# A change to a kernel

A Trainium2 kernel in raw Bass. Each change is traced through the code before it is run; then its result is given, and at the end why.

## The inputs

From the reference program:

~~~python
D_MODEL = 1024
BATCH = 1
SEQ = 1024
DEPTH = 1
DEC_BATCH = 1
DEC_SEQ = 64
PAST_LEN = 512
CHUNK = 64
D_MIX = D_MODEL
D_CONV = D_MIX // 4
D_ATT = D_MIX // 2
D_SC = D_MIX - D_CONV - D_ATT
N_HEADS_B = 8
HEAD_DIM_B = D_ATT // N_HEADS_B
CONV_A_WIDTH = 31
CONV_C_WIDTH = 3
BAND_CHUNKS = 8
BAND_PAST = BAND_CHUNKS * CHUNK
REL_CLIP = 128
N_REL = 2 * REL_CLIP + 1
N_MEM = 256
N_HEADS_X = 4
HEAD_DIM_X = D_MODEL // N_HEADS_X
D_FF = 4 * D_MODEL
EPS = 1e-6
NEG = -1e30
IN_COLS = 2 * D_CONV + 3 * D_ATT + 3 * D_SC
SPLITS = (D_CONV, 2 * D_CONV, 2 * D_CONV + D_ATT, 2 * D_CONV + 2 * D_ATT, 2 * D_CONV + 3 * D_ATT,
          2 * D_CONV + 3 * D_ATT + D_SC, 2 * D_CONV + 3 * D_ATT + 2 * D_SC)
kernel_name = 'hybrid_streaming_encoder_step'
~~~

The reference program's inputs, by name, type and shape:

~~~text
x_prompt: float32 [1, 1024, 1024]
x_sample: float32 [1, 64, 1024]
cache_conv_a: float32 [1, 1, 30, 256]
cache_band_k: float32 [1, 1, 512, 8, 64]
cache_band_v: float32 [1, 1, 512, 8, 64]
cache_conv_c: float32 [1, 1, 2, 256]
cache_mem_k: float32 [1, 1, 256, 4, 256]
cache_mem_v: float32 [1, 1, 256, 4, 256]
mem_prompt: float32 [1, 256, 1024]
norm_mix: float32 [1, 1024]
w_in: float32 [1, 1024, 2816]
conv_a_w: float32 [1, 31, 256]
conv_a_b: float32 [1, 256]
ln_a_g: float32 [1, 256]
ln_a_b: float32 [1, 256]
q_norm: float32 [1, 64]
k_norm: float32 [1, 64]
rel_bias: float32 [1, 8, 257]
conv_c_w: float32 [1, 3, 256]
out_norm: float32 [1, 1024]
w_out: float32 [1, 1024, 1024]
norm_x: float32 [1, 1024]
norm_mem: float32 [1, 1024]
w_xq: float32 [1, 1024, 1024]
w_xk: float32 [1, 1024, 1024]
w_xv: float32 [1, 1024, 1024]
xq_norm: float32 [1, 256]
xk_norm: float32 [1, 256]
w_xo: float32 [1, 1024, 1024]
norm_ff: float32 [1, 1024]
w_up: float32 [1, 1024, 4096]
w_down: float32 [1, 4096, 1024]
~~~

## The kernel

This version passes the check below. Parts that the changes do not touch are left out, as marked.

~~~python
from contextlib import ExitStack
import numpy as np
import concourse.bass as bass
from concourse import mybir
F32 = mybir.dt.float32
F32R = mybir.dt.float32r
ACT = mybir.ActivationFunctionType
ALU = mybir.AluOpType
AX = mybir.AxisListType
P = 128
D = 1024
KT = D // P
SEQ, DEC = 1024, 64
NCH = 3
CH = 364
T = NCH * CH
TOK = SEQ + DEC
# ... lines 18 to 23 left out
BC = [(0, 384, (0, 1, 2)), (384, 768, (3, 4, 5)), (768, T, (6, 7, 8))]
# ... lines 25 to 35 left out
HC = 272
HT = 544
N_PAIR = 15
N_PROD = 7 * N_PAIR
IN_ORDER = [0, 2, 1, 3, 18, 20, 16, 19, 21, 17] + list(range(4, 16))
TAPS = {4: 4, 5: 3, 6: 3, 7: 5, 8: 3, 9: 3, 10: 6, 11: 5, 12: 4, 13: 5, 14: 6, 15: 5, 16: 5, 17: 5}
class Semaphores:
    def __init__(self, sem):
# ... lines 44 to 148 left out
        self.x_pv = sem("x_pv")
        self.x_ohi = sem("x_ohi")
        self.x_olo = sem("x_olo")
        self.o_pad = sem("o_pad")
        self.y1_in = sem("y1_in")
        self.y2_out = sem("y2_out")
        self.y2_in = sem("y2_in")
        self.w_inx0 = sem("w_inx0")
        self.w_inx1 = sem("w_inx1")
        self.t_x = sem("t_x")
        self.t_f = sem("t_f")
        self.t_hi = sem("t_hi")
        self.t_lo = sem("t_lo")
        self.sp_sum = sem("sp_sum")
        self.sp_hi = sem("sp_hi")
        self.sp_lo = sem("sp_lo")
        self.prod = sem("prod")
        self.p_copy = sem("p_copy")
        self.u_add = sem("u_add")
        self.u_rel = sem("u_rel")
        self.u_sq = sem("u_sq")
        self.h_sq = sem("h_sq")
        self.h_out0 = sem("h_out0")
# ... lines 172 to 177 stand in the diff
        self.d_lo = sem("d_lo")
# ... lines 179 to 184 stand in the diff
class CrossOperands:
    def __init__(self, Q, KV):
        self.Q, self.KV = Q, KV
def build(nc, xT, memT, slabs, params, rbrev, ctxa, ctxc, kcT, vc, mkcT, mvc,
          o_y, o_ca, o_cc, o_k, o_v, o_kc, o_vc, o_mk, o_mv):
    ctx = ExitStack()
    with ctx:
        base = (nc.sbuf_base + 31) // 32 * 32
        TB = 4 * T
        A0, B0, Y0, W0 = base, base + 16 * TB, base + 32 * TB, base + 40 * TB
        R0 = W0 + 3 * 8192
        def at(name, shape, dt, off):
            return nc.alloc_sbuf_tensor_at(name, shape, dt, offset=off, align_bytes=16)
        def sem(name):
            return ctx.enter_context(nc.semaphore(name))
        A = [at("A_hi", [P, KT * T], F32R, A0), at("A_lo", [P, KT * T], F32R, A0 + 8 * TB)]
        B = [at("B_hi", [P, KT * T], F32R, B0), at("B_lo", [P, KT * T], F32R, B0 + 8 * TB)]
        Y = at("Y", [P, KT * T], F32, Y0)
        RAW = at("w_raw", [P, 2, D], F32, W0)
        WH = at("w_hi", [P, 2, D], F32R, W0 + 8192)
        WL = at("w_lo", [P, 2, D], F32R, W0 + 16384)
        TT = at("square", [P, T], F32, R0)
        RSTD = at("rstd", [P, T], F32, R0 + TB)
# ... lines 208 to 257 left out
        PT = [[at(f"pt_{n}{r}", [P, 4, 256], F32R, W0 + 4096 * (2 * r + x)) for x, n in enumerate(("hi", "lo"))]
# ... lines 259 to 274 left out
        for h, (q0, kv0) in enumerate(((B0 + 2 * TB, B0 + 10 * TB), (A0 + 8 * TB, A0 + 12 * TB), (A0, A0 + 4 * TB))):
# ... lines 276 to 279 left out
        CX, XR = CX + CX[1:2], XR + XR[1:2]
        XPT = [at("xpt_hi", [P, 2, 512], F32R, W0 + 8192), at("xpt_lo", [P, 2, 512], F32R, W0 + 8192 + 4096)]
        XS = at("x_scores", [P, 2, 2, NMEM], F32, W0 + 16384)
        HID = TT
        TH = [at(f"t{i}_hi", [P, 4, HT], F32R, B0 + 2 * i * TB) for i in range(4)]
        TL = [at(f"t{i}_lo", [P, 4, HT], F32R, B0 + (8 + 2 * i) * TB) for i in range(4)]
        TF = [at(f"t{i}_raw", [P, 4, HT], F32, B0 + (8 + 2 * i) * TB) for i in range(4)]
        TX = {i: at(f"x1{i}_scaled", [P, 4, HT], F32, B0 + 2 * i * TB) for i in (1, 3)}
        WQ = [at("wq_hi", [P, 4, 512], F32R, W0 + 8192), at("wq_lo", [P, 4, 512], F32R, W0 + 16384)]
        RAWX = at("w_raw_x", [P, 2, D], F32, Y0)
        SW = at("w_sum", [P, 4, 512], F32, Y0 + 8192)
        TMP = at("prod_tmp", [P, 3, HT], F32, Y0 + 16384)
        HST = at("hid_stage", [P, 2, SEQ + DEC], F32, Y0 + 22912)
        HD = [B, A]
        HR = [at("hid_raw_b", [P, KT * T], F32, B0 + 8 * TB), at("hid_raw_a", [P, KT * T], F32, A0 + 8 * TB)]
        hid_d = nc.dram_tensor("hid_d", [32, P, TOK], F32, kind="Internal").ap()
        y2_d = nc.dram_tensor("y2_d", [KT, P, T], F32, kind="Internal").ap()
        def y(i):
            return Y[:, i * T:(i + 1) * T]
        Y4, Y5 = y(4), y(5)
        PS = ctx.enter_context(nc.psum_tensor("ps", [P, 8, 512], F32))
        s = Semaphores(sem)
        w_in = [s.w_in0, s.w_in1]
# ... lines 303 to 309 stand in the diff
            return PAR[:, _cols[name] + i:_cols[name] + i + 1]
        def ps_tile(par):
            return PS[:, 3 * par:3 * par + 3, 0:CH]
        def chunks(ap):
            return ap.rearrange("p (c n) -> p c n", n=CH)
        def act_split(e, sl, par, tile_needed):
            e.wait_ge(w_in[par], sl * 8 + (16 - 8 * par - 8 * S_IN // 2))
            e.wait_ge(s.tile_done, tile_needed)
            e.activation(WH[:, par], RAW[:, par], ACT.Copy).then_inc(s.w_hi, 1)
        def dve_split(e, sl, par):
            e.wait_ge(s.w_hi, sl + 1)
            e.tensor_tensor(WL[:, par], RAW[:, par], WH[:, par].bitcast(F32), ALU.subtract).then_inc(s.w_lo, 1)
        def act_split_mem(e, i, q):
            e.wait_ge((w_in if q < 2 else w_in_mem)[q % 2], i * 16 + 16)
            e.wait_ge(s.tile_done, i * 4 + (q - 1))
            e.activation(WH[:, q % 2], (RAW if q < 2 else RAWM)[:, q % 2], ACT.Copy).then_inc(s.w_hi, 1)
        def dve_split_mem(e, i, q):
            e.wait_ge(s.w_hi, i * 4 + (q + 1))
            e.tensor_tensor(WL[:, q % 2], (RAW if q < 2 else RAWM)[:, q % 2], WH[:, q % 2].bitcast(F32), ALU.subtract)\
                .then_inc(s.w_lo, 1)
        def act_split2(e, sl, par):
            e.wait_ge(w_in[par], 8 * (sl - par) + 16 - 8 * S_IN // 2)
            e.activation(W2[0][:, par], RAW2[:, par], ACT.Copy).then_inc(s.w_hi, 1)
# ... lines 333 to 335 left out
        def cache_lo(e, j):
            r = AT[j % 2]
            for n, (dst, src) in enumerate(((r.KC, RKC[:, :]), (r.VC, RVC[:, :, :]))):
# ... lines 339 to 356 left out
        def pe_part(e, par, wpar, X, ks, W=None, k0=0, woff=0, first=True, last=True, kwait=None):
            wh, wl = W or (WH, WL)
            for n, k in enumerate(ks):
# ... lines 360 to 362 left out
                for m, (wt, xt) in enumerate(((wh, X[0]), (wh, X[1]), (wl, X[0]))):
                    for c in range(NCH):
                        col = (k0 + k) * T + c * CH
                        ins = e.matmul(PS[:, 3 * par + c, 0:CH], wt[:, wpar, w], xt[:, col:col + CH],
# ... lines 367 to 369 left out
        def pe_tile(e, par, wpar, X, nk=KT, **more):
            pe_part(e, par, wpar, X, range(nk), **more)
# ... lines 372 to 379 left out
        def pe_stat(e, cnt, pairs, rhs, bc_seen):
# ... lines 381 to 384 left out
            for b, t0 in enumerate(BLK):
                for n, src in enumerate(pairs):
# ... lines 387 to 390 left out
        def pe_bcast(e, cnt, src, first_wait=None, chunks=(0, 1, 2)):
# ... lines 392 to 395 left out
            for c in chunks:
                lo, hi, blocks = BC[c]
# ... lines 398 to 405 left out
                for b in blocks:
                    ins = e.transpose(PS[:, bank, BLK[b] - lo:BLK[b] - lo + P], src(b), ID[:, :])
                ins.then_inc(s.bc_done, 1)
                cnt.bc += 1
        def act_bcast(e, cnt, dst):
            for c, (lo, hi, blocks) in enumerate(BC):
                bank = 6 if c == 1 else 7
                e.wait_ge(s.bc_done, cnt.bc + 1)
                e.activation(dst[:, lo:hi], PS[:, bank, 0:hi - lo], ACT.Copy).then_inc(s.bc_used, 1)
# ... lines 415 to 451 left out
        N_XU, N_XQ = 20, 12
        def xblocks(u):
            return 1 if u % 5 == 4 else 2
        def xexps(u):
            return 9 * (u // 5) + 2 * (u % 5)
        def xgroup(u):
            return 3 * (u // 5) + (u % 5) // 2, u % 5 in (1, 3, 4)
        X_SPLIT = {0: ((1, 0), (1, 1)), 1: ((1, 2),), 2: ((1, 3),), 3: ((2, 0),), 4: ((2, 1),), 5: ((2, 2),), 6: ((2, 3),),
                   10: ((3, 0), (3, 1)), 11: ((3, 2),), 12: ((3, 3),)}
        def pair_raw(p):
            return RAW if p % 2 == 0 else RAWX
        def pair_wait(e, p, half):
            if p % 2 == 0:
                e.wait_ge(w_in[half], 448 + 16 * (p // 2 + 1))
            else:
                e.wait_ge(w_inx[half], 16 * (p // 2 + 1))
        def left(p, i):
            raw = pair_raw(p)
            plain = {0: raw[:, 0, 0:512], 3: raw[:, 0, 512:1024], 6: raw[:, 1, 512:1024]}
            return plain[i] if i in plain else SW[:, {1: 0, 2: 1, 4: 2, 5: 3}[i]]
        def bank(p, i):
            return {1: 2, 5: 2, 3: 4}.get(i, 6 if p % 2 == 0 else 0)
        def ps_pair(b):
# ... lines 475 to 483 stand in the diff
            return HST[:, m, n * HT:(n + 1) * HT]
        K_AC, K_O = (6, 7, 0, 1), (2, 3, 4, 5)
        block = ctx.enter_context(nc.Block())
        N_STAT_X = 17
        @block.sync
        def _(sp):
            sp.dma_start(PAR[:, :], params).then_inc(s.params_in, 16)
            for par in range(2):
                sp.dma_start(MR[:, 4 * par:4 * par + 4], memT[4 * par:4 * par + 4].rearrange("k p n -> p k n"))\
                    .then_inc(mem_in[par], 16)
                sp.dma_start(RAW[:, par], slabs[par]).then_inc(w_in[par], 16)
            for par in range(2):
                sp.dma_start(RAWM[:, par], slabs[2 + par]).then_inc(w_in_mem[par], 16)
            with sp.Fori(1, S_IN // 4) as i:
                for q in range(4):
                    sp.wait_ge(s.w_lo, i * 4 + q - 3)
                    sp.dma_start((RAW if q < 2 else RAWM)[:, q % 2],
                                 slabs[bass.ds(i * 4 + q, 1)].rearrange("o p c -> p (o c)"))\
                        .then_inc((w_in if q < 2 else w_in_mem)[q % 2], 16)
            for par in range(2):
                sp.wait_ge(s.w_lo, S_IN + par - 3)
                sp.dma_start(RAW[:, par], slabs[S_IN + par]).then_inc(w_in[par], 16)
            def load(i, buf):
                for par in range(2):
                    sp.wait_ge(s.w_lo, i * 2 + par - 1)
                    sp.dma_start(buf[:, par], slabs[bass.ds(i * 2 + par, 1)].rearrange("o p c -> p (o c)"))\
                        .then_inc(w_in[par], 16)
            with sp.Fori(S_IN // 2 + 1, S_OUT // 2) as i:
                load(i, RAW)
            sp.wait_ge(s.pv_done, 27)
            load(S_OUT // 2, RAW2)
            sp.wait_ge(s.pv_done, N_U)
            load(S_OUT // 2 + 1, RAW)
            def load_kv(h):
                for n, src in enumerate((o_mk[2 * h:2 * h + 2].rearrange("k p n -> p k n"),
# ... lines 519 to 521 left out
                    sp.dma_start(XR[h][:, n].rearrange("p (k n) -> p k n", k=2), src).then_inc(xkv_in[h % 2], 16)
            with sp.Fori(S_OUT // 2 + 2, S_XQ // 2 + 1) as i:
                load(i, RAW)
            sp.wait_ge(s.mem_stored, 32)
            sp.wait_ge(s.tile_done, S_XQ)
            load_kv(0)
            with sp.Fori(S_XQ // 2 + 1, S_XO // 2) as i:
                load(i, RAW)
            sp.wait_ge(s.tile_done, S_XO)
            load_kv(1)
            sp.wait_ge(s.xkv_hi, 2)
            load_kv(2)
            sp.wait_ge(s.xkv_hi, 4)
            sp.wait_ge(s.x_pv, 6)
            load_kv(3)
            sp.wait_ge(s.x_pv, 9)
            load(S_XO // 2, RAW2)
            with sp.Fori(S_XO // 2 + 1, S_UP // 2 + 1) as i:
                load(i, RAW)
            for p in range(N_PAIR):
                if p == 0:
                    sp.wait_ge(s.w_lo, S_UP + 2)
                elif p == 1:
                    sp.wait_ge(s.t_lo, 16)
                    sp.wait_ge(s.y2_out, 16 * KT)
                else:
                    sp.wait_ge(s.sp_lo, 7 * (p - 1))
                for half in range(2):
                    sp.dma_start(pair_raw(p)[:, half], slabs[S_UP + 2 + 2 * p + half])\
                        .then_inc((w_in if p % 2 == 0 else w_inx)[half], 16)
            for d in range(32):
                if d < 2:
                    sp.wait_ge(s.sp_lo, N_PROD)
                else:
# ... lines 556 to 561 stand in the diff
                if k:
                    g.wait_ge(s.x_in, 16 * k)
                g.dma_start(y(k), xT[k]).then_inc(s.x_in, 16)
                if k == 0:
                    g.memset(ID[:, :], 0.0).then_inc(s.zero_ready, 1)
                    g.wait_ge(s.zero_ready, 1)
                    g.affine_select(out=ID[:, :], in_=ID[:, :], compare_op=ALU.not_equal, fill=1.0, base=0,
                                    pattern=[[-1, P]], channel_multiplier=1).then_inc(s.const_ready, 1)
                    g.memset(SEL[:, :], 0.0).then_inc(s.zero_ready, 1)
                    g.wait_ge(s.zero_ready, 2)
                    for n, (ap, value) in enumerate((
                            (ONE[:, :], 1.0), (SEL[0:64, 0:1], 1.0),
                            (SEL[64:128, 1:2], 1.0), (EPSC[:, :], EPS), (ACC[:, :], 0.0))):
                        g.wait_ge(s.const_ready, n + 1)
                        g.memset(ap, value).then_inc(s.const_ready, 1)
            g.wait_ge(s.mk_norm, 8)
            g.dma_start(o_mk.rearrange("k p n -> p k n"), KV[:, 0:8]).then_inc(s.mem_stored, 16)
            g.wait_ge(s.mv_cp, 4)
            g.dma_start(o_mv.rearrange("a p n -> p a n"), VMN[:, :, :]).then_inc(s.mem_stored, 16)
            g.wait_ge(s.stat_done, 3)
            g.dma_start(UE[:, :, CA + SEQ:2 * CA + SEQ], ctxa.rearrange("i p n -> p i n")).then_inc(s.ctx_in, 16)
            for i in range(2):
                g.wait_ge(s.sq_done, 8)
                g.wait_ge(s.a_lo, 8)
# ... lines 586 to 590 left out
            g.tensor_scalar(BX[:, :], BX[:, :], -1.0, 0.0, ALU.mult, ALU.add).then_inc(s.bx_done, 1)
# ... lines 592 to 630 left out
            for j in range(4):
                g.dma_start(o_v[j], QKV[8 + j][:, 512:TOK]).then_inc(s.kv_out, 16)
            g.wait_ge(s.rep_out, 16)
            for j in range(4):
# ... lines 635 to 643 left out
                g.dma_start(o_k[j], QKV[4 + j][:, 512:TOK]).then_inc(s.kv_out, 16)
# ... lines 645 to 654 left out
                    g.wait_ge(s.y1_out, 16 * k)
                g.dma_start(y1_d[k], y(k)).then_inc(s.y1_out, 16)
            g.wait_ge(s.xkv_lo, 2)
            g.wait_ge(s.xq_lo, 2)
            for u in sorted(X_SPLIT):
                for h, part in X_SPLIT[u]:
                    x_lo_part(g, h, part)
            g.wait_ge(s.xq_lo, 8)
            g.wait_ge(s.y1_out, 128)
            for k in range(KT):
                if k:
                    g.wait_ge(s.y1_in, 16 * k)
                g.dma_start(y(k), y1_d[k]).then_inc(s.y1_in, 16)
            for m in range(KT):
                g.wait_ge(s.tile_read, S_XO + m + 1)
                if m:
                    g.wait_ge(s.y2_out, 16 * m)
                g.dma_start(y2_d[m], y(m)).then_inc(s.y2_out, 16)
            for j in range(2):
                g.wait_ge(s.h_sq, j + 1)
                g.dma_start(hid_d[j], HID[:, 0:TOK]).then_inc(h_out[j], 16)
            def hid_store(p, half):
                g.wait_ge(s.u_sq, 4 * p + 3 + half)
# ... lines 678 to 685 stand in the diff
                elif q == 1:
# ... lines 687 to 717 stand in the diff
        def _(e):
            cnt = Count()
            e.wait_ge(s.params_in, 16)
            for half in range(2):
                e.wait_ge(mem_in[half], 16)
                for k in range(4 * half, 4 * half + 4):
                    e.activation(MX[0][:, k * NMEM:(k + 1) * NMEM], MR[:, k], ACT.Copy,
                                 scale=par_col("norm_mem", k)).then_inc(s.mem_hi, 1)
                e.wait_ge(w_in[half], 16)
                e.activation(WH[:, half], RAW[:, half], ACT.Copy).then_inc(s.w_hi, 1)
            e.activation(MSQ[:, :, :], MR[:, :, :], ACT.Square).then_inc(s.mem_sq, 1)
            def x_hi(k):
                e.wait_ge(s.x_in, k * 16 + 16)
                e.wait_ge(s.params_in, 16)
                e.activation(A[0][:, bass.ds(k * T, T)], Y[:, bass.ds(k * T, T)], ACT.Copy,
                             scale=PAR[:, bass.ds(k + _cols["norm_mix"], 1)]).then_inc(s.a_hi, 1)
            act_split_mem(e, 0, 2)
            e.wait_ge(s.stat_done, 1)
            e.wait_ge(s.const_ready, 6)
            e.activation(CKR[:, 0:2], PS[:, 6, 0:4:2], ACT.Sqrt, bias=EPSC[:, :], scale=1.0 / D)\
                .then_inc(s.stat_read, 1)
            cnt.stat += 1
            e.wait_ge(s.bc_done, 1)
# ... lines 741 to 1011 left out
            def xo_hi(q):
                h, g = divmod(q, 3)
                e.wait_ge(s.x_pv, q + 1)
                for d in range(2):
                    lo, c, w = (512 * g, 0, 512) if g < 2 else (SEQ, 64, 64)
                    col = (2 * h + d) * T + lo
# ... lines 1018 to 1051 left out
            def t_hi(k):
                for n, i in enumerate((0, 2, 1, 3)):
# ... lines 1054 to 1058 left out
            def prod_copy(q):
# ... lines 1060 to 1062 left out
                e.wait_ge(s.prod, q + 1)
                if p:
                    e.wait_ge(s.u_add, 3 * (p - 1) + (1, 2, 3)[i])
                e.activation(halves(TMP[:, i]), ps_pair(bank(p, i)), ACT.Copy).then_inc(s.p_copy, 1)
            def left_hi(q):
                p, i = divmod(q, 7)
                if q < 2:
                    e.wait_ge(s.tile_done, S_UP + 1)
                elif q < 4:
                    e.wait_ge(s.tile_done, S_UP + 2)
                else:
                    e.wait_ge(s.prod, q - 3)
                if i in (0, 3):
                    pair_wait(e, p, 0)
                elif i == 6:
                    pair_wait(e, p, 1)
                else:
                    e.wait_ge(s.sp_sum, 4 * p + {1: 1, 2: 2, 4: 3, 5: 4}[i])
                e.activation(WQ[0][:, q % 4], left(p, i), ACT.Copy).then_inc(s.sp_hi, 1)
            def hid_square(q):
                p, i = divmod(q, 7)
                if i < 3:
                    return
                e.wait_ge(s.u_rel, 4 * p + i - 2)
# ... lines 1087 to 1093 stand in the diff
                par = (d + 1) % 2
                e.wait_ge(w_in[par], 448 + 128 + 16 * (d // 2 + 1))
                if d < 2:
                    e.wait_ge(s.prod, N_PROD - 1 + d)
                else:
                    e.wait_ge(s.d_done, d - 1)
                e.activation(WH[:, par], RAW[:, par], ACT.Copy).then_inc(s.d_hi, 1)
            quad_scaled(0)
            quad_scaled(1)
            t_hi(0)
            quad_scaled(2)
            act_root(e, cnt, D)
            t_hi(1)
            quad_scaled(3)
            act_bcast(e, cnt, RSTD)
            t_hi(2)
            hidden_std(0)
            t_hi(3)
            left_hi(0)
            hidden_std(1)
            for q in range(1, N_PROD):
                if q >= 4:
                    prod_copy(q - 4)
                left_hi(q)
                if q >= 5:
                    hid_square(q - 5)
            for q in range(N_PROD - 5, N_PROD):
# ... lines 1121 to 1134 stand in the diff
                if KT + d < 32:
                    hid_hi(KT + d)
        @block.vector
        def _(e):
            cnt = Count()
            e.wait_ge(s.params_in, 16)
            for half in range(2):
                for k in range(4 * half, 4 * half + 4):
                    e.wait_ge(s.mem_hi, k + 1)
                    sl = slice(k * NMEM, (k + 1) * NMEM)
                    e.scalar_tensor_tensor(MX[1][:, sl], MR[:, k], par_col("norm_mem", k), MX[0][:, sl].bitcast(F32),
                                           ALU.mult, ALU.subtract).then_inc(s.mem_lo, 1)
                dve_split(e, half, half)
            e.wait_ge(s.mem_sq, 1)
            e.tensor_reduce(MSUM[:, :], MSQ[:, :, :].rearrange("p k n -> p n k"), AX.X, ALU.add).then_inc(s.mem_sum, 1)
            def x_lo(k):
                e.wait_ge(s.a_hi, k + 1)
                e.scalar_tensor_tensor(A[1][:, bass.ds(k * T, T)], Y[:, bass.ds(k * T, T)],
                                       PAR[:, bass.ds(k + _cols["norm_mix"], 1)],
                                       A[0][:, bass.ds(k * T, T)].bitcast(F32), ALU.mult, ALU.subtract)\
                    .then_inc(s.a_lo, 1)
            def add_sq(n):
                e.wait_ge(s.sq_done, n + 1)
                e.tensor_tensor(ACC[:, :], ACC[:, :], TT[:, :], ALU.add).then_inc(s.acc_done, 1)
# ... lines 1159 to 1189 left out
            def evac(i, dst):
                e.wait_ge(s.tile_done, S_IN + i + 1)
                e.wait_ge(s.bc_used, 4)
                e.tensor_tensor(chunks(dst), ps_tile(i % 2), chunks(RSTD[:, :]), ALU.mult).then_inc(s.tile_read, 1)
# ... lines 1194 to 1198 left out
            for i in (6, 7):
                e.memset(y(i)[:, TOK:T], 0.0).then_inc(s.pad_ready, 1)
# ... lines 1201 to 1216 left out
            def glu(i):
# ... lines 1218 to 1222 left out
                e.tensor_tensor(UE[:, i, 2 * CA + SEQ:UEW], y(2)[:, SEQ:TOK], y(3)[:, SEQ:TOK], ALU.mult)\
# ... lines 1224 to 1232 left out
            def conv_taps(n):
                for _ in range(n):
# ... lines 1235 to 1240 left out
                    if j == 0:
                        e.tensor_scalar(CAV[:, h], UE[:, h, j:j + CAW], w, par_col("conv_a_b", h), ALU.mult, ALU.add)\
                            .then_inc(s.conv_step, 1)
                    elif j < CA:
                        e.wait_ge(s.conv_step, tap[0] - 1)
                        e.scalar_tensor_tensor(CAV[:, h], UE[:, h, j:j + CAW], w, CAV[:, h], ALU.mult, ALU.add)\
                            .then_inc(s.conv_step, 1)
                    else:
# ... lines 1249 to 1252 left out
                        for lo, n_, src in ((0, SEQ, 0), (SEQ, DEC, SEQ + CA)):
                            e.scalar_tensor_tensor(y(h)[:, lo:lo + n_], UE[:, h, j + src:j + src + n_], w,
                                                   CAV[:, h, src:src + n_], ALU.mult, ALU.add)\
                                .then_inc(s.conv_step, 1)
                    tap[0] += 1
            def conv_c(i, out):
                for j in range(3):
# ... lines 1260 to 1266 left out
                    else:
                        e.wait_ge(s.c3_done, 3 * i + j)
                        e.scalar_tensor_tensor(out[:, 0:T - CC], src, w, out[:, 0:T - CC], ALU.mult, ALU.add)\
                            .then_inc(s.c3_done, 1)
            def group_sum(n):
                e.wait_ge(s.g_sq, 2 * n + 2)
                e.tensor_tensor(TT[:, :], TT[:, :], Y4, ALU.add).then_inc(s.g_sum, 1)
            for i in range(4, 22):
# ... lines 1275 to 1286 left out
                elif i in (5, 8):
# ... lines 1288 to 1292 left out
                    e.tensor_tensor(y(c)[:, 2 * CC + SEQ:T], a[:, SEQ:TOK], b[:, SEQ:TOK], ALU.mult)\
                        .then_inc(s.uc_done, 1)
                    conv_c(c, a)
                elif i in (6, 9):
# ... lines 1297 to 1303 left out
                    e.tensor_tensor(y(6 + c)[:, SEQ:TOK], b[:, SEQ:TOK], a[:, SEQ + CC:T - CC], ALU.mult)\
# ... lines 1305 to 1330 left out
                if i == 20:
# ... lines 1332 to 1338 left out
                    for h in range(2):
                        e.wait_ge(s.ya_sig, h + 1)
                        e.scalar_tensor_tensor(y(h), y(h), par_col("ln_a_b", h), SGM[h][:, :], ALU.add, ALU.mult)\
# ... lines 1342 to 1345 left out
            def heads_nrm(dst, gain, done, c):
                lo, hi, _ = BC[c]
                e.wait_ge(s.bc_done, cnt.bc + 1)
                e.scalar_tensor_tensor(dst[:, lo:hi], dst[:, lo:hi], gain, PS[:, 6 if c == 1 else 7, 0:hi - lo],
# ... lines 1350 to 1372 left out
            def biased(n):
# ... lines 1374 to 1379 left out
                for h in range(2):
                    m = 2 * (n % 2) + h
                    e.tensor_tensor_reduce(
                        out=SS[n % 2][:, h, 0:cols], in0=PS[:, 2 * h:2 * h + 2].rearrange("p a b -> p (a b)")[:, 0:cols],
                        in1=BIAS[j % 2][:, h, off:off + cols], scale=1.0, scalar=3e38, op0=ALU.add, op1=ALU.min,
# ... lines 1385 to 1404 left out
            for i in range(2, 6):
                e.memset(y(i)[:, TOK:T], 0.0).then_inc(s.pad_ready, 1)
            e.wait_ge(s.gq_ready, 2)
            def o_add(i):
                e.wait_ge(s.o_sq, i + 1)
                e.wait_ge(s.o_sum, i - 1)
                e.tensor_tensor(OS[0][:, :], OS[0][:, :], OS[1][:, :], ALU.add).then_inc(s.o_sum, 1)
# ... lines 1412 to 1418 left out
            def ya_norm(chunks):
                for c in chunks:
                    lo, hi, _ = BC[c]
                    e.wait_ge(s.bc_done, cnt.bc + 1)
                    for h in range(2):
                        ins = e.scalar_tensor_tensor(y(h)[:, lo:hi], y(h)[:, lo:hi], par_col("out_norm", h),
                                                     PS[:, 6 if c == 1 else 7, 0:hi - lo], ALU.mult, ALU.mult)
# ... lines 1426 to 1473 left out
            def residual(t0, i, par, norm, src_in, acc0):
# ... lines 1475 to 1477 left out
                ym = Y[:, bass.ds(m * T, T)]
                e.tensor_tensor(chunks(ym), ps_tile(par), chunks(ym), ALU.add).then_inc(s.tile_read, 1)
                e.wait_ge(s.a_hi, m + (acc0 + 1))
                e.wait_ge(s.tile_read, m + (t0 + 1))
                e.scalar_tensor_tensor(A[1][:, bass.ds(m * T, T)], ym, PAR[:, bass.ds(m + _cols[norm], 1)],
# ... lines 1483 to 1486 left out
                e.tensor_tensor(ACC[:, :], ACC[:, :], TT[:, :], ALU.add).then_inc(s.acc_done, 1)
# ... lines 1488 to 1494 left out
            def xevac(i):
# ... lines 1496 to 1499 left out
                e.tensor_tensor(chunks(y(i)), ps_tile(i % 2), chunks(RSTD[:, :]), ALU.mult).then_inc(s.tile_read, 1)
            def xq_nrm(h, chunks):
                e.wait_ge(s.xs_sq, 2 * h + 2)
                for c in chunks:
                    lo, hi, _ = BC[c]
# ... lines 1505 to 1507 left out
                    for k in range(2):
                        ins = e.scalar_tensor_tensor(y(2 * h + k)[:, lo:hi], y(2 * h + k)[:, lo:hi],
                                                     GQ[:, 1 + k:2 + k], PS[:, 6 if c == 1 else 7, 0:hi - lo],
# ... lines 1511 to 1513 left out
            def xmin(u):
# ... lines 1515 to 1519 left out
                e.tensor_reduce(MIN[:, m:m + nb], PS[:, u % 2, 0:nb * NMEM].rearrange("p (b k) -> p b k", k=NMEM),
                                AX.X, ALU.min).then_inc(s.x_min, 1)
# ... lines 1522 to 1535 left out
            for i in range(8):
# ... lines 1537 to 1540 left out
                if i % 2:
# ... lines 1542 to 1548 left out
                    e.tensor_tensor(XSQ[0][:, :], XSQ[0][:, :], XSQ[1][:, :], ALU.add).then_inc(s.xs_sum, 1)
# ... lines 1550 to 1562 left out
            def xo_lo(q):
                h, g = divmod(q, 3)
                for d in range(2):
                    lo, c, w = (512 * g, 0, 512) if g < 2 else (SEQ, 64, 64)
                    col = (2 * h + d) * T + lo
# ... lines 1568 to 1572 left out
            for u in range(N_XU):
# ... lines 1574 to 1586 left out
                if u == 8:
                    for X in B:
# ... lines 1589 to 1591 left out
                        e.memset(X[:, :].bitcast(F32).rearrange("p (k t) -> p k t", t=T)[:, :, TOK:T], 0.0)\
# ... lines 1593 to 1607 left out
            def relu_std(j):
# ... lines 1609 to 1611 left out
                e.scalar_tensor_tensor(chunks(HID[:, :]), ps_tile(j % 2), 0.0, chunks(RSTD[:, :]),
                                       ALU.max, ALU.mult).then_inc(s.tile_read, 1)
            def t_raw(k):
                lo, hi = slice(0, HT), slice(HT, 2 * HT)
                g1, g2 = par_col("norm_ff", k), par_col("norm_ff", k + 4)
                e.wait_ge(s.t_x, 2 * k + 1)
                e.scalar_tensor_tensor(TF[0][:, k], y(k)[:, hi], g1, TX[1][:, k], ALU.mult, ALU.subtract)\
                    .then_inc(s.t_f, 1)
                e.wait_ge(s.t_x, 2 * k + 2)
                e.scalar_tensor_tensor(TF[2][:, k], y(k + 4)[:, hi], g2, TX[3][:, k], ALU.mult, ALU.subtract)\
                    .then_inc(s.t_f, 1)
                e.wait_ge(s.t_f, 4 * k + 1)
                e.scalar_tensor_tensor(TF[1][:, k], y(k + 4)[:, hi], g2, TF[0][:, k], ALU.mult, ALU.subtract)\
                    .then_inc(s.t_f, 1)
                e.wait_ge(s.t_f, 4 * k + 3)
                e.scalar_tensor_tensor(TF[3][:, k], y(k + 4)[:, lo], g2, TF[1][:, k], ALU.mult, ALU.subtract)\
                    .then_inc(s.t_f, 1)
            def t_lo(k):
                for n, i in enumerate((0, 2, 1, 3)):
# ... lines 1631 to 1633 left out
            def left_sum(q):
# ... lines 1635 to 1637 left out
                if i == 1:
# ... lines 1639 to 1642 left out
                    e.tensor_tensor(SW[:, 0], a21, a22, ALU.add).then_inc(s.sp_sum, 1)
# ... lines 1644 to 1656 left out
            def combine(q):
# ... lines 1658 to 1664 left out
                if i < 6:
                    t = {3: 0, 4: 1, 5: 2}[i]
                    e.wait_ge(s.p_copy, 3 * p + t + 1)
                    e.tensor_tensor(halves(hid_half(i)), ps_pair(bank(p, i)), halves(TMP[:, t]), ALU.add)\
                        .then_inc(s.u_add, 1)
                else:
                    e.scalar_tensor_tensor(halves(hid_half(i)), ps_pair(bank(p, i)), 0.0, halves(RSTD[:, 0:HT]),
# ... lines 1672 to 1680 left out
            def hid_lo(t):
                q, k = divmod(t, KT)
                sl = slice(k * T, k * T + TOK)
                e.wait_ge(s.h_hi, t + 1)
                e.tensor_tensor(HD[q % 2][1][:, sl], HR[q % 2][:, sl], HD[q % 2][0][:, sl].bitcast(F32), ALU.subtract)\
                    .then_inc(s.h_lo, 1)
            def down_lo(d):
                par = (d + 1) % 2
                e.wait_ge(s.d_hi, d + 1)
                e.tensor_tensor(WL[:, par], RAW[:, par], WH[:, par].bitcast(F32), ALU.subtract).then_inc(s.d_lo, 1)
            t_raw(0)
            t_raw(1)
            t_lo(0)
            t_raw(2)
            dve_recip(e, cnt)
            cnt.bc += 3
            t_lo(1)
            t_raw(3)
            e.wait_ge(s.bc_used, cnt.used(cnt.bc))
            relu_std(0)
            t_lo(2)
            t_lo(3)
            left_sum(1)
            left_lo(0)
            relu_std(1)
            for q in range(1, N_PROD):
                if q >= 4:
                    combine(q - 4)
                if q + 1 < N_PROD:
                    left_sum(q + 1)
                left_lo(q)
# ... lines 1712 to 1740 stand in the diff
            e.wait_ge(s.const_ready, 6)
            def mem_tile(par, first=False):
                for k in range(KT):
                    if first:
                        e.wait_ge(s.mem_lo, k + 1)
                    for m, (wt, xt) in enumerate(((WH, MX[0]), (WH, MX[1]), (WL, MX[0]))):
                        ins = e.matmul(PS[:, 3 * par, 0:NMEM], wt[:, par, k * P:(k + 1) * P],
                                       xt[:, k * NMEM:(k + 1) * NMEM],
                                       start=(k == 0 and m == 0), stop=(k == KT - 1 and m == 2))
                ins.then_inc(s.tile_done, 1)
            e.wait_ge(s.w_lo, 1)
            mem_tile(0, first=True)
            e.wait_ge(s.mem_sum, 1)
            for b in range(2):
                ins = e.matmul(PS[:, 6, 2 * b:2 * b + 2], MSUM[:, b * P:(b + 1) * P], ONE[:, :], start=True, stop=True)
            ins.then_inc(s.stat_done, 1)
            cnt.stat += 1
            e.wait_ge(s.ck_rc, 1)
            for b in range(2):
                ins = e.transpose(PS[:, 7, b * P:(b + 1) * P], CKC[:, b:b + 1].to_broadcast([P, P]), ID[:, :])
            ins.then_inc(s.bc_done, 1)
            cnt.bc += 1
            e.wait_ge(s.w_lo, 2)
            mem_tile(1)
# ... lines 1765 to 1859 left out
            def scores(n):
# ... lines 1861 to 1869 left out
                q0 = P * b if b < 8 else TOK - P
# ... lines 1871 to 1875 left out
                for K, k0, w, bank in parts:
                    for m, (qx, kx) in enumerate(((0, 0), (1, 0), (0, 1))):
# ... lines 1878 to 1896 left out
            def values(n):
# ... lines 1898 to 1904 left out
                for kt in range(tiles):
# ... lines 1906 to 1908 left out
                    for m, (vx, px) in enumerate(((0, 0), (0, 1), (1, 0))):
# ... lines 1910 to 1937 left out
            for n in range(N_U):
# ... lines 1939 to 1953 left out
                if n in (27, 28):
# ... lines 1955 to 1957 left out
                    pe_bcast(e, cnt, crc, rc_wait(n_rc), chunks=(0, 1) if n == 27 else (2,))
# ... lines 1959 to 1994 left out
            for h in range(3):
                xq_tile(2 * h + 2)
                if h:
                    pe_bcast(e, cnt, crc, chunks=(2,))
# ... lines 1999 to 2001 left out
                pe_bcast(e, cnt, crc, rc_wait(n_rc), chunks=(0, 1))
            def xscores(u):
# ... lines 2004 to 2013 left out
                for b in range(xblocks(u)):
                    q0 = P * (2 * p + b) if p < 4 else TOK - P
                    steps = [(k, qx, kx) for k in range(2) for qx, kx in ((0, 0), (1, 0), (0, 1))]
                    for n, (k, qx, kx) in enumerate(steps):
# ... lines 2018 to 2031 left out
            def xvalues(q):
# ... lines 2033 to 2042 left out
                for d in range(2):
                    steps = [(k, vx, px) for k in range(2) for vx, px in ((0, 0), (0, 1), (1, 0))]
                    for n, (k, vx, px) in enumerate(steps):
# ... lines 2046 to 2053 left out
            pe_bcast(e, cnt, crc, chunks=(2,))
# ... lines 2055 to 2096 left out
            def right(i, x, k, c):
                if i in (0, 3, 5):
                    k0, n0 = {0: (0, 0), 3: (4, 0), 5: (4, 1)}[i]
                    col = (k0 + k) * T + n0 * HT + c * HC
                    return A[x][:, col:col + HC]
                t = {1: 0, 2: 1, 4: 2, 6: 3}[i]
                return (TH, TL)[x][t][:, k, c * HC:(c + 1) * HC]
            def product(q):
# ... lines 2105 to 2126 left out
                elif i == 5:
                    e.wait_ge(s.p_copy, 3 * p + 2)
                else:
                    e.wait_ge(s.u_add, 3 * p + 2)
                b = bank(p, i)
                for k in range(4):
                    if p == 0 and i in (1, 2, 4, 6):
                        e.wait_ge(s.t_lo, 4 * k + {1: 1, 4: 2, 2: 3, 6: 4}[i])
                    for m, (wx, xx) in enumerate(((0, 0), (0, 1), (1, 0))):
                        for c in range(2):
                            ins = e.matmul(PS[:, b + c, 0:HC], WQ[wx][:, q % 4, k * P:(k + 1) * P], right(i, xx, k, c),
                                           start=(i in (0, 1, 3) and k == 0 and m == 0),
                                           stop=(k == 3 and m == 2), skip_group_check=(i in (2, 4, 5, 6)))
                ins.then_inc(s.prod, 1)
            for q in range(N_PROD):
                product(q)
            def down(d):
                q, m = divmod(d, KT)
                par = (d + 1) % 2
                X = HD[q % 2]
                e.wait_ge(s.d_lo, d + 1)
                if d == 0:
                    e.wait_ge(s.u_add, 3 * N_PAIR)
                elif d == 1:
# ... lines 2151 to 2165 stand in the diff
_OUTS = {"o_y": (KT, P, T), "o_ca": (2, 2, P, CA), "o_cc": (2, 2, P, CC), "o_k": (4, P, 576), "o_v": (4, P, 576),
         "o_kc": (4, P, 448), "o_vc": (448, 512), "o_mk": (KT, P, NMEM), "o_mv": (2, P, D)}
def layout(inp):
    f = lambda n: np.asarray(inp[n])
    xT = np.zeros((D, T), np.float32)
    xT[:, :SEQ] = f("x_prompt")[0].T
    xT[:, SEQ:TOK] = f("x_sample")[0].T
    def k1024(w):
        return w.reshape(KT, P, -1, P).transpose(2, 1, 0, 3).reshape(-1, P, D)
    down = f("w_down")[0]
    slabs = np.concatenate([k1024(f("w_xk")[0]), k1024(f("w_xv")[0]), k1024(f("w_in")[0])[IN_ORDER],
                            k1024(f("w_out")[0]), k1024(f("w_xq")[0]), k1024(f("w_xo")[0]), k1024(f("w_up")[0])]
                           + [k1024(down[q * D:(q + 1) * D]) for q in range(4)])
    def cols(v):
        return v.reshape(-1, P).T
    par = np.concatenate([
        cols(f("norm_mix")[0]), cols(f("norm_x")[0]), cols(f("norm_ff")[0]), cols(f("norm_mem")[0]),
        cols(f("out_norm")[0]), cols(f("ln_a_g")[0]), cols(f("ln_a_b")[0]), cols(f("conv_a_b")[0]),
        cols(f("conv_a_w")[0]), cols(f("conv_c_w")[0]), cols(np.tile(f("q_norm")[0], 2)),
        cols(np.tile(f("k_norm")[0], 2)), cols(f("xq_norm")[0]), cols(f("xk_norm")[0])], axis=1)
    a = {
        "xT": xT.reshape(KT, P, T), "memT": f("mem_prompt")[0].T.reshape(KT, P, NMEM), "slabs": slabs, "params": par,
        "rbrev": f("rel_bias")[0][:, ::-1],
        "ctxa": f("cache_conv_a")[0, 0].T.reshape(2, P, CA), "ctxc": f("cache_conv_c")[0, 0].T.reshape(2, P, CC),
# ... lines 2190 to 2194 left out
def returned(o):
    yT = o["o_y"].reshape(D, T)
# ... lines 2197 to 2202 left out
    return tuple(c(x) for x in (
        yT[:, :SEQ].T[None], yT[:, SEQ:TOK].T[None], ca[0][None, None], band(kn[:512]), band(vn[:512]), cc[0][None, None],
# ... lines 2205 to 2216 left out
~~~

## The check

Each version is built for the chip and then run in the instruction-level simulator with its race detector on. The run must end, and the outputs must be finite and agree with the reference within bounds. A version can fail by a data race, a semaphore race, a deadlock, NaN or inf, wrong values, a read of memory that it has not written, or a refusal by the build. The simulator fills memory that was never written with NaN and refuses most reads of bytes that still belong to an earlier tile.

## Change 1, to the kernel above

~~~diff
--- before.py
+++ after.py
@@ -172,6 +172,8 @@
         self.h_out1 = sem("h_out1")
         self.h_in0 = sem("h_in0")
         self.h_in1 = sem("h_in1")
+        self.h_in2 = sem("h_in2")
+        self.h_in3 = sem("h_in3")
         self.h_hi = sem("h_hi")
         self.h_lo = sem("h_lo")
         self.d_hi = sem("d_hi")
@@ -179,6 +181,11 @@
         self.d_done = sem("d_done")
         self.d_read = sem("d_read")
         self.stored = sem("stored")
+        self.d_piece = sem("d_piece")
+        self.d_piece_read = sem("d_piece_read")
+        self.piece_out0 = sem("piece_out0")
+        self.piece_out1 = sem("piece_out1")
+        self.piece_out2 = sem("piece_out2")
 class BandOperands:
     def __init__(self, Q, K, V, KC, VC):
         self.Q, self.K, self.V, self.KC, self.VC = Q, K, V, KC, VC
@@ -303,7 +310,9 @@
         w_in_mem = [s.w_in_mem0, s.w_in_mem1]
         w_inx = [s.w_inx0, s.w_inx1]
         h_out = [s.h_out0, s.h_out1]
-        h_in = [s.h_in0, s.h_in1]
+        h_in = [s.h_in0, s.h_in1, s.h_in2, s.h_in3]
+        piece_out = [s.piece_out0, s.piece_out1, s.piece_out2]
+        PIECES = ((0, CH), (CH, 2 * CH), (2 * CH, TOK))
         mem_in = [s.mem_in0, s.mem_in1]
         xkv_in = [s.xkv_in0, s.xkv_in1]
         def par_col(name, i=0):
@@ -475,9 +484,6 @@
             return PS[:, b:b + 2, 0:HC]
         def halves(ap):
             return ap.rearrange("p (c n) -> p c n", n=HC)
-        def ps_down(d):
-            b = 4 * (d % 2)
-            return PS[:, b:b + 4, 0:HC]
         QUAD = {3: (0, 0), 4: (1, 1), 5: (0, 1), 6: (1, 0)}
         def hid_half(i):
             m, n = QUAD[i]
@@ -556,6 +562,11 @@
                     sp.wait_ge(s.d_lo, d - 1)
                 par = (d + 1) % 2
                 sp.dma_start(RAW[:, par], slabs[S_DN + d]).then_inc(w_in[par], 16)
+            for c, (lo, hi) in enumerate(PIECES):
+                sp.wait_ge(s.d_piece_read, c + 1)
+                sp.dma_start(o_y[KT - 1][:, lo:hi], y(KT - 1)[:, lo:hi]).then_inc(piece_out[c], 16)
+            for c in range(NCH):
+                sp.wait_ge(piece_out[c], 16)
         @block.gpsimd
         def _(g):
             for k in range(KT):
@@ -678,8 +689,8 @@
                 g.dma_start(hid_d[2 * p + 2 + half], HST[:, half]).then_inc(h_out[half], 16)
             def hid_load(t):
                 q, k = divmod(t, KT)
-                if t >= 2:
-                    g.wait_ge(h_in[t % 2], 16 * (t // 2))
+                if t >= 4:
+                    g.wait_ge(h_in[t % 4], 16 * (t // 4))
                 g.wait_ge(h_out[t % 2], 16 * (t // 2 + 1))
                 if q == 0:
                     g.wait_ge(s.prod, 7 * (N_PAIR - 1) + (2, 3, 5, 7)[k // 2])
@@ -687,31 +698,34 @@
                     g.wait_ge(s.prod, N_PROD)
                 else:
                     g.wait_ge(s.d_done, 8 * (q - 1))
-                g.dma_start(HR[q % 2][:, k * T:k * T + TOK], hid_d[t]).then_inc(h_in[t % 2], 16)
+                g.dma_start(HR[q % 2][:, k * T:k * T + TOK], hid_d[t]).then_inc(h_in[t % 4], 16)
             for p in range(N_PAIR - 1):
                 hid_store(p, 0)
                 hid_store(p, 1)
-            for t in range(4):
+            for t in range(6):
                 hid_load(t)
             hid_store(N_PAIR - 1, 0)
-            hid_load(4)
-            hid_load(5)
             hid_load(6)
             hid_load(7)
             hid_store(N_PAIR - 1, 1)
-            for m in range(KT):
+            def y2_load(m):
                 if m == 0:
                     g.wait_ge(s.h_out0, 16 * 16)
                     g.wait_ge(s.h_out1, 16 * 16)
                 else:
                     g.wait_ge(s.y2_in, 16 * m)
                 g.dma_start(y(m), y2_d[m]).then_inc(s.y2_in, 16)
-            for t in range(KT, 32):
+            y2_load(0)
+            y2_load(1)
+            for m in range(2, KT):
+                y2_load(m)
+                hid_load(KT + m - 2)
+            for t in range(2 * KT - 2, 32):
                 hid_load(t)
-            for m in range(KT):
+            for m in range(KT - 1):
                 g.wait_ge(s.d_read, 24 + m + 1)
                 g.dma_start(o_y[m], y(m)).then_inc(s.stored, 16)
-            g.wait_ge(s.stored, 128)
+            g.wait_ge(s.stored, 16 * (KT - 1))
             for q, v in ((s.state_out, 96), (s.mem_stored, 32), (s.cache_out, 32), (s.kv_out, 128)):
                 g.wait_ge(q, v)
         @block.scalar
@@ -1087,7 +1101,7 @@
                 e.activation(hid_half(i), hid_half(i), ACT.Square).then_inc(s.u_sq, 1)
             def hid_hi(t):
                 q, k = divmod(t, KT)
-                e.wait_ge(h_in[t % 2], 16 * (t // 2 + 1))
+                e.wait_ge(h_in[t % 4], 16 * (t // 4 + 1))
                 e.activation(HD[q % 2][0][:, k * T:k * T + TOK], HR[q % 2][:, k * T:k * T + TOK], ACT.Copy)\
                     .then_inc(s.h_hi, 1)
             def down_hi(d):
@@ -1121,14 +1135,20 @@
                 if q > N_PROD - 5:
                     prod_copy(q)
                 hid_square(q)
-                if q == N_PROD - 4:
+                i = q % 7
+                if i == 3:
                     hid_hi(0)
                     hid_hi(1)
-                if q == N_PROD - 2:
+                if i == 4:
                     down_hi(0)
+                    hid_hi(2)
+                if i == 5:
+                    hid_hi(3)
+                    hid_hi(4)
+            hid_hi(5)
             down_hi(1)
-            for t in range(2, KT):
-                hid_hi(t)
+            hid_hi(6)
+            hid_hi(7)
             for d in range(32):
                 if d + 2 < 32:
                     down_hi(d + 2)
@@ -1712,29 +1732,38 @@
                 if q >= 4:
                     relu(q - 4)
             for q in range(N_PROD - 4, N_PROD):
+                i = q % 7
+                if i == 5:
+                    hid_lo(0)
+                    hid_lo(1)
+                    down_lo(0)
+                if i == 6:
+                    hid_lo(2)
+                    hid_lo(3)
                 combine(q)
                 relu(q)
-                if q == N_PROD - 4:
-                    hid_lo(0)
-                    hid_lo(1)
-                if q == N_PROD - 2:
-                    down_lo(0)
+            hid_lo(4)
+            hid_lo(5)
             down_lo(1)
-            for t in range(2, KT):
-                hid_lo(t)
-            for d in range(32):
+            hid_lo(6)
+            hid_lo(7)
+            for d in range(31):
                 m = d % KT
                 e.wait_ge(s.d_done, d + 1)
                 if d < KT:
                     e.wait_ge(s.y2_in, 16 * (m + 1))
                 else:
                     e.wait_ge(s.d_read, d - KT + 1)
-                ym = halves(y(m)[:, 0:TOK])
-                e.tensor_tensor(ym, ps_down(d), ym, ALU.add).then_inc(s.d_read, 1)
+                e.tensor_tensor(chunks(y(m)), ps_tile(d % 2), chunks(y(m)), ALU.add).then_inc(s.d_read, 1)
                 if d + 2 < 32:
                     down_lo(d + 2)
                 if KT + d < 32:
                     hid_lo(KT + d)
+            e.wait_ge(s.d_read, 24)
+            for c, (lo, hi) in enumerate(PIECES):
+                e.wait_ge(s.d_piece, c + 1)
+                e.tensor_tensor(y(KT - 1)[:, lo:hi], PS[:, 3 + c, 0:hi - lo], y(KT - 1)[:, lo:hi], ALU.add)\
+                    .then_inc(s.d_piece_read, 1)
         @block.tensor
         def _(e):
             cnt = Count()
@@ -2151,15 +2180,25 @@
                     e.wait_ge(s.u_rel, 4 * N_PAIR)
                 else:
                     e.wait_ge(s.d_read, d - 1)
-                for k in range(KT):
-                    if m == 0:
-                        e.wait_ge(s.h_lo, 8 * q + k + 1)
-                    for n, (wt, xt) in enumerate(((WH, X[0]), (WH, X[1]), (WL, X[0]))):
-                        for c in range(4):
-                            ins = e.matmul(PS[:, 4 * (d % 2) + c, 0:HC], wt[:, par, k * P:(k + 1) * P],
-                                           xt[:, k * T + c * HC:k * T + (c + 1) * HC],
-                                           start=(k == 0 and n == 0), stop=(k == KT - 1 and n == 2))
-                ins.then_inc(s.d_done, 1)
+                if d < 31:
+                    for k in range(KT):
+                        if m == 0:
+                            e.wait_ge(s.h_lo, 8 * q + k + 1)
+                        for n, (wt, xt) in enumerate(((WH, X[0]), (WH, X[1]), (WL, X[0]))):
+                            for c in range(NCH):
+                                lo, hi = PIECES[c]
+                                ins = e.matmul(PS[:, 3 * (d % 2) + c, 0:hi - lo], wt[:, par, k * P:(k + 1) * P],
+                                               xt[:, k * T + lo:k * T + hi],
+                                               start=(k == 0 and n == 0), stop=(k == KT - 1 and n == 2))
+                    ins.then_inc(s.d_done, 1)
+                else:
+                    for c, (lo, hi) in enumerate(PIECES):
+                        for k in range(KT):
+                            for n, (wt, xt) in enumerate(((WH, X[0]), (WH, X[1]), (WL, X[0]))):
+                                ins = e.matmul(PS[:, 3 + c, 0:hi - lo], wt[:, par, k * P:(k + 1) * P],
+                                               xt[:, k * T + lo:k * T + hi],
+                                               start=(k == 0 and n == 0), stop=(k == KT - 1 and n == 2))
+                        ins.then_inc(s.d_piece, 1)
             for d in range(32):
                 down(d)
 _INS = ["xT", "memT", "slabs", "params", "rbrev", "ctxa", "ctxc", "kcT", "vc", "mkcT", "mvc"]
~~~

### Trace

1. Hunks in order.
- New semaphores `h_in2`, `h_in3`, `d_piece`, `d_piece_read`, `piece_out0..2`.
- `h_in` has four entries. `PIECES` = (0,364), (364,728), (728,1088).
- `ps_down` is removed.
- Sync stores `o_y[7]` in three pieces.
- `hid_load` uses `t % 4`. GpSimd reorders hid loads, hid stores and y2 loads, and stores only m < 7.
- `hid_hi` uses `t % 4`. The tail order of `hid_hi`/`down_hi` on ScalarE is new.
- VectorE: new tail order; 31 adds through `ps_tile(d % 2)` and `chunks(y(m))`; three piece adds.
- TensorE: `down(d)` writes banks `3 * (d % 2) + c` with widths 364, 364, 360; d = 31 goes piece by piece into banks 3..5.

2. `h_in`. t=0..3 each use their own semaphore and ScalarE waits for 16. t=4 waits `h_in0 >= 16` before issue, and `hid_hi(4)` waits 32. t=31 waits `h_in3 >= 112`, and `hid_hi(31)` waits 128. Only one DMA is in flight per semaphore, and `hid_load` is called in rising t (0..5, 6, 7, 8..13, 14..31). No wait can be met by the wrong load.

3. `h_out` waits with loads running ahead. `hid_load(t)` waits `h_out[t % 2] >= 16 * (t // 2 + 1)`. For t ≤ 7 that is at most 64, long passed. For t=30, 31 it is 256, which `y2_load(0)` has already waited for. `hid_store` waits `u_sq`.

4. Deadlock in the tail, with p = 14 and q = 100..104 on ScalarE (i = 2..6).
- Loads 0,1 need `prod >= 100`, loads 2,3 need 101, loads 4,5 need 103, loads 6,7 need 105.
- `hid_store(14, 0)` needs `u_sq >= 59`, given by `hid_square` at i=5. That comes before `hid_hi(3)` and `hid_hi(4)`.
- `hid_store(14, 1)` needs `u_sq >= 60` at i=6, before `hid_hi(5)`.
- ScalarE at i=3 runs `hid_square(101)`, then `hid_hi(0)`, `hid_hi(1)`; loads 0..5 depend only on `prod`.
- VectorE at q=103 runs `hid_lo(0)`, `hid_lo(1)` and `down_lo(0)` (needs `d_hi >= 1`, given at ScalarE i=4 after `u_rel >= 58`, from `relu(102)`, earlier on VectorE).
- At q=104, `hid_lo(3)` needs `h_hi >= 4`, given after `hid_square(103)`, which needs `relu(103)`, already issued.
- `down_hi(0)` needs `prod >= 104` and the slab, loaded after `sp_lo >= 105`; all `left_lo` precede the tail.
- The products 101..104 are released by `u_add`/`p_copy` of i ≤ 4 in the printed waits (`p_copy >= 44`, `u_add >= 44`), i.e. `combine(102)`, ahead of the moved calls. `prod_copy(q)` of lines left out is not visible in full.
No cycle forms. `h_hi` and `h_lo` still count in order 0..7, and `d_hi`, `d_lo` in order 0, 1.

5. `hid_hi(t)` overwrites B_hi block t, which aliases `TH[t // 2]` (2·TB each). It runs after its load, which waited `prod` for the product that reads that `TH`/`TL` (i = 1, 2, 4, 6 give counts 100, 101, 103, 105). The wait chain closes this.

6. y2 loads interleaved with hid loads 8..13. These wait `prod >= 105`, already met. `y2_load(0)` waits both `h_out >= 256`, so HST in Y is drained, and `u_sq = 60` implies `combine`, TMP and SW are finished. Loads 16+ wait `d_done >= 8 * (q - 1)`; load 24..31 waits 16, which is below the new final count of 31.

7. PSUM banks under the new mapping. Even d uses 0..2, odd d uses 3..5. `down(0)` waits `u_add >= 45`; the products of p=14 use banks 6,7, 2,3 and 4,5. Is bank 2 free? i=5 (bank 2,3) is read by `combine` i=5, the 45th `u_add`. Banks 0,1 belong to odd p, long read. `down(1)` writes 3..5 after `u_rel >= 60`, so `combine` i=3 and i=5 are done. For d ≥ 2, `d_read >= d - 1` covers the read of tile d−2. For d=31, `d_read >= 30` covers d=29, the last reader of 3..5. Each piece add reads bank 3+c while TensorE writes bank 4+c, a different bank.

8. The third chunk. `ps_tile(par)` is `PS[:, 3 * par:3 * par + 3, 0:CH]`, so the add reads columns 0:364 of banks 2 and 5. `down` writes only `0:hi - lo` = 0:360 there. Who wrote columns 360:364? `pe_part` writes `PS[:, 3 * par + c, 0:CH]` for both parities in the earlier projections, last in the two `hidden_std` tiles read by `relu_std`. PS is one tensor, so the bytes are written. The Trainium skill, "PSUM — Partial Sum Buffer", states that a `first_mm` matmul clears only the bits and that unwritten bytes of the region keep their old data, readable by VectorE. The products write 0:272 and leave 360:364 alone.

9. Are those stale values finite? They are w_up tiles times A's pad columns 1088:1092. `relu_std` reads the same columns through `ps_tile` and multiplies by RSTD. A's pad comes from `y(m)` over the full T in `residual`, which starts from zero-padded `xT`. B's pad is zeroed at `u == 8`. So the values are finite, and the write is ordered by `tile_done` long before.

10. The y side. `chunks(y(m))` now covers 1088:1092. `y2_load` writes the full `y(m)` from `y2_d[m]`, itself stored at full T. The add waits `y2_in >= 16 * (m + 1)`. The pad gains stale finite values; `returned` takes `yT[:, :SEQ]` and `yT[:, SEQ:TOK]` only, so they are dropped.

11. y(7). Adds at d = 7, 15, 23 give `d_read` 8, 16, 24. `e.wait_ge(s.d_read, 24)` orders the piece adds after d=23. The pieces are disjoint column ranges. `d_piece` increments sit on the last matmul of each piece, and matmuls complete in order per the Trainium skill, "TensorE: Matmul & The Clock Gate". X for d=31 is A, complete since `h_lo >= 32` at d=24; weights by `d_lo >= 32`, from `down_lo(31)` at d=29. `down_hi(31)` needs `d_done >= 30`, which is reached.

12. Stores. GpSimd m = 0..6 waits `d_read >= 25..31`; the final count is 31, and `stored` reaches 112. Sync waits `d_piece_read >= c + 1` and has one semaphore per DMA. Columns 1088:1092 of `o_y[7]` are never written. `_OUTS` gives `o_y` width T, but the printed `returned` slices stop at TOK, so those columns do not enter the compared outputs.

13. Build. Matmul widths ≤ 512 and even, one bank each, every group opens with `start`. The piece add has one PSUM input. Seven more semaphores against the 256 on the core, of which some are reserved; the total cannot be counted, as most of the class is left out, but its roughly 140 lines leave room.

14. Weighing. No race, cycle or miscount shows in the printed lines. The riskiest new access is the read of PSUM columns 360:364 of banks 2 and 5, closed by the earlier `e.matmul(PS[:, 3 * par + c, 0:CH], ...)` in `pe_part`, with the result confined to pad columns. Next is the unwritten pad of `o_y[7]`, closed by the slices in `returned`. The version is expected to pass.

Verdict before the run: it passes the check (chance of passing: 77 in 100).

### Result

The version passed the check. It also gave the right result on a Trainium2 chip.

## Why change 1 passed

A near version read memory that it had not written, or went out of bounds:

~~~text
RuntimeError: Attempt to read data for sbuf tensor B_hi_51 (id: 8) accessed memory that's potentially conflicting with
  - t0_hi_164 (line 204, 
~~~

From that version to this one:

~~~diff
--- before.py
+++ after.py
@@ -2187,14 +2187,15 @@
                         for n, (wt, xt) in enumerate(((WH, X[0]), (WH, X[1]), (WL, X[0]))):
                             for c in range(NCH):
-                                ins = e.matmul(PS[:, 3 * (d % 2) + c, 0:CH], wt[:, par, k * P:(k + 1) * P],
-                                               xt[:, k * T + c * CH:k * T + (c + 1) * CH],
+                                lo, hi = PIECES[c]
+                                ins = e.matmul(PS[:, 3 * (d % 2) + c, 0:hi - lo], wt[:, par, k * P:(k + 1) * P],
+                                               xt[:, k * T + lo:k * T + hi],
                                                start=(k == 0 and n == 0), stop=(k == KT - 1 and n == 2))
                     ins.then_inc(s.d_done, 1)
                 else:
-                    for c in range(NCH):
+                    for c, (lo, hi) in enumerate(PIECES):
                         for k in range(KT):
                             for n, (wt, xt) in enumerate(((WH, X[0]), (WH, X[1]), (WL, X[0]))):
-                                ins = e.matmul(PS[:, 3 + c, 0:CH], wt[:, par, k * P:(k + 1) * P],
-                                               xt[:, k * T + c * CH:k * T + (c + 1) * CH],
+                                ins = e.matmul(PS[:, 3 + c, 0:hi - lo], wt[:, par, k * P:(k + 1) * P],
+                                               xt[:, k * T + lo:k * T + hi],
                                                start=(k == 0 and n == 0), stop=(k == KT - 1 and n == 2))
                         ins.then_inc(s.d_piece, 1)
~~~

The weakest place was the new chunking of the down projection. Three chunks of `CH` = 364 cover `T` = 1092 columns per block. `hid_hi` writes only `HD[q % 2][0][:, k * T:k * T + TOK]`, and `hid_lo` writes `slice(k * T, k * T + TOK)`, 1088 columns. In blocks 0, 2, 4 and 6 of `B_hi`, columns 1088:1092 lie in bytes that `TH` used, and they are not rewritten afterwards.

`TH[0]` holds 4 × 544 × 4 = 8704 bytes from `B0`. The pad of block 0 lies at bytes 4352 to 4368, inside it. The near version read `xt[:, k * T + c * CH:k * T + (c + 1) * CH]`, which for c = 2 reaches 1092. The message names this pair: `B_hi_51` against `t0_hi_164`. The read is likely in `down(0)` at k = 0. The rule is the simulator's: most reads of bytes that still belong to an earlier tile are refused, this matmul's among them.

The passing version ends the third piece at `(2 * CH, TOK)` and reads `xt[:, k * T + lo:k * T + hi]`, only columns written under the name `B_hi`. The add still reads PSUM columns 360:364 of banks 2 and 5. `pe_part` wrote them earlier, and they land in pad columns that `returned` drops. The chip run also gave the right result.

The trace in hindsight. The forecast was right, but the place where the near version broke was never checked. Step 8 noted the bound `0:hi - lo` = 0:360 only on the PSUM side. No step compared the read `xt[:, k * T + lo:k * T + hi]` with the TOK-wide writes of `hid_hi` and `hid_lo`; step 5 covered only the write over `TH`. Steps 8, 10 and 12 closed the other pad risks. One clause of step 4 is too strong: loads 0..5 do not depend only on `prod`, since each also waits `h_out` and loads 4 and 5 wait `h_in`; steps 2 and 3 treat those waits, and the conclusion stands. Steps 4, 7, 8, 9 and 13 rested partly on left-out lines or a guess: `prod_copy`, `relu`, `hidden_std`, the pad values, the semaphore total. The result settles the tail order, the semaphore count and the unwritten pad of `o_y[7]`.

To carry over. When a matmul's chunk width changes over a padded SBUF buffer that aliases an earlier tile, compare the last column read with the last column written under the buffer's current name.
